# A change to a kernel

A Trainium2 kernel in Tile for eight cores. Each change is traced through the code before it is run; then its result is given, and at the end why.

## The inputs

From the reference program:

~~~python
D_MODEL = 2048
BATCH = 1
SEQ = 256
DEPTH = 1
GLA_HEADS = 4
GLA_DK = D_MODEL // 8
GLA_DV = D_MODEL // 4
GLA_KEY = GLA_HEADS * GLA_DK
GLA_VAL = GLA_HEADS * GLA_DV
GLA_GATE_RANK = 16
GLA_TAU = 16.0
GLA_CHUNK = 64
HY_WIDTH = D_MODEL
HY_ORDER = 2
HY_SHORT = 3
HY_EMB = 33
HY_FILTER_HIDDEN = 64
HY_FAST_DECAY = 0.3
HY_SLOW_DECAY = 1.5
HY_DECAY_TARGET = 1e-2
HY_FILTER_OUT = HY_ORDER * 2 * HY_WIDTH
N_BRANCH = 2
D_FF = 4 * D_MODEL
LN_EPS = 1e-5
DEEPNORM_ALPHA = (2 * DEPTH) ** 0.25
DEEPNORM_BETA = (8 * DEPTH) ** -0.25
IN_SPLIT_SIZES = (GLA_KEY, GLA_KEY, GLA_VAL, GLA_VAL, GLA_GATE_RANK, GLA_GATE_RANK, 3 * HY_WIDTH, N_BRANCH * D_MODEL)
IN_WIDTH = sum(IN_SPLIT_SIZES)
kernel_name = 'hybrid_gla_hyena_deepnorm_block'
~~~

The reference program's inputs, by name, type and shape, before any split over the cores:

~~~text
x: bfloat16 [1, 256, 2048]
w_in: bfloat16 [1, 2048, 16416]
gla_wa2_f: bfloat16 [1, 16, 1024]
gla_ba_f: bfloat16 [1, 1024]
gla_wa2_b: bfloat16 [1, 16, 1024]
gla_ba_b: bfloat16 [1, 1024]
gla_norm_g: bfloat16 [1, 2048]
w_gla_o: bfloat16 [1, 2048, 2048]
hy_conv_w: bfloat16 [1, 3, 6144]
hy_conv_b: bfloat16 [1, 6144]
hy_w1: bfloat16 [1, 33, 64]
hy_b1: bfloat16 [1, 64]
hy_w2: bfloat16 [1, 64, 64]
hy_b2: bfloat16 [1, 64]
hy_w3: bfloat16 [1, 64, 64]
hy_b3: bfloat16 [1, 64]
hy_w4: bfloat16 [1, 64, 8192]
hy_b4: bfloat16 [1, 8192]
hy_freq: bfloat16 [1, 64]
hy_skip: bfloat16 [1, 2, 2048]
w_hy_o: bfloat16 [1, 2048, 2048]
w_out: bfloat16 [1, 2048, 2048]
ln1_g: bfloat16 [1, 2048]
ln1_b: bfloat16 [1, 2048]
w_ff1: bfloat16 [1, 2048, 8192]
w_ff2: bfloat16 [1, 8192, 2048]
ln2_g: bfloat16 [1, 2048]
ln2_b: bfloat16 [1, 2048]
~~~

## The kernel

This version passes the check below.

~~~python
import math
import numpy as np
import ml_dtypes
import concourse.bass as bass
from concourse import mybir
BF = mybir.dt.bfloat16
F32 = mybir.dt.float32
U16 = mybir.dt.uint16
ALU = mybir.AluOpType
AF = mybir.ActivationFunctionType
ENG = mybir.EngineType
G8 = [list(range(8))]
CORES = ("core_a", "core_b", "hbm")
EPS = 1e-5
ALPHA = 2.0 ** 0.25
def input_shard_spec():
    return {
        "gla_norm_g": (None, CORES),
        "w_gla_o": (None, None, CORES),
        "w_hy_o": (None, None, CORES),
        "w_out": (None, CORES, None),
        "w_ff1": (None, None, CORES),
        "w_ff2": (None, CORES, None),
        "hy_skip": (None, None, CORES),
    }
def _consts():
    n = np.arange(256, dtype=np.float64)
    f = np.arange(256, dtype=np.float64)
    ang = 2 * np.pi * np.outer(n, f + 0.5) / 512.0
    C, S = np.cos(ang), np.sin(ang)
    cols = []
    for M in (C, S):
        cols.append(M.reshape(2, 128, 256).transpose(1, 0, 2).reshape(128, 512))
    p = np.arange(128)
    W = np.zeros((128, 136))
    W[p, 8 + 8 * (p % 16)] = 1
    cols.append(W)
    cols.append(((p[:, None] // 8) == (p[None] // 8)).astype(np.float64))
    cols.append((p[None] >= p[:, None]).astype(np.float64))
    E8 = np.zeros((128, 128))
    E8[p % 8, p] = 1
    cols.append(E8)
    for M in (C.T, S.T):
        cols.append(M.reshape(2, 128, 256).transpose(1, 0, 2).reshape(128, 512))
    base = np.concatenate(cols, 1).astype(ml_dtypes.bfloat16)
    L = 256
    t = np.linspace(0.0, 1.0, L, dtype=np.float32)[:, None]
    bands = 16
    fb = np.linspace(1e-4, bands - 1, bands, dtype=np.float32)
    wpos = (np.float32(2.0 * math.pi) * np.arange(L, dtype=np.float32) / np.float32(L)).astype(np.float32)
    a = wpos[:, None] * fb[None]
    emb = np.concatenate([t, np.cos(a), -np.sin(a)], -1).astype(np.float32)
    mn, mx = math.log(1e-2) / 1.5, math.log(1e-2) / 0.3
    deltas = np.abs(np.linspace(mn, mx, 2048, dtype=np.float32))
    dec = np.exp(-t * deltas[None])
    dec2 = np.stack([dec, dec], 1)
    dec2[0, 1, :] = 0.0
    dec2 = dec2.reshape(2, 128, 2, 2048).transpose(1, 0, 2, 3).reshape(128, 4, 2048)
    rest, parts = np.ascontiguousarray(emb.T), []
    for _ in range(3):
        parts.append(rest.astype(ml_dtypes.bfloat16))
        rest = rest - parts[-1].astype(np.float32)
    return (np.eye(128).astype(ml_dtypes.bfloat16), base, np.concatenate(parts, 0),
            np.ascontiguousarray(dec2).astype(ml_dtypes.bfloat16))
def kernel(tc, ins, outs):
    nc = tc.nc
    eye_np, base_np, embT_np, dec_np = _consts()
    NB = base_np.shape[1]
    eye_d = nc.inline_tensor(eye_np, name="cst_eye")
    base_d = nc.inline_tensor(base_np, name="cst_base")
    emb_d = nc.inline_tensor(embT_np, name="cst_emb")
    dec_d = nc.inline_tensor(dec_np, name="cst_dec")
    out = outs[0]
    pools = []
    def P(cm):
        pools.append(cm)
        return cm.__enter__()
    cp = P(tc.sbuf_pool(name="cp", bufs=1))
    wp = P(tc.sbuf_pool(name="wp", bufs=9))
    sp0 = P(tc.sbuf_pool(name="sp", bufs=1))
    class _SP:
        nb = {"t512": 6, "t1024": 12, "t2048": 7, "t4096": 3}
        def tile(self, shape, dt, name, tag=None):
            b = math.prod(shape[1:]) * (2 if dt == BF else 4)
            tag = f"t{b}"
            if tag not in self.nb:
                return sp0.tile(shape, dt, name=name)
            return sp0.tile(shape, dt, name=name, tag=tag, bufs=self.nb[tag])
    sp = _SP()
    bp = P(tc.sbuf_pool(name="bp", bufs=3))
    wk = sp
    ps = P(tc.psum_pool(name="ps", bufs=6))
    ps2 = P(tc.psum_pool(name="ps2", bufs=2))
    def mm(o, l, r, st, sp_):
        nc.tensor.matmul(o, l, r, start=st, stop=sp_)
    order = tc.manual_schedule(engines={ENG.PE, ENG.SP})
    order.__enter__()
    warm = cp.tile([1, 2], F32, name="warm")
    nc.gpsimd.memset(warm[:], 0.0)
    h3 = cp.tile([65, 256], BF, name="h3")
    nc.gpsimd.memset(h3[64:65, :], 1.0)
    aft = cp.tile([33, 256], BF, name="aft")
    nc.gpsimd.memset(aft[32:33, :], 1.0)
    wa2 = cp.tile([33, 2, 128], BF, name="wa2")
    nc.gpsimd.memset(wa2[:], 0.0)
    dmy = cp.tile([128, 256], BF, name="dmy")
    nc.vector.memset(dmy[:], 0.0)
    ident = cp.tile([128, 128], BF, name="ident")
    nc.scalar.dma_start(out=ident[:], in_=eye_d[:, :])
    xd = ins["x"]
    xn = wp.tile([128, 2, 2048], BF, name="xn", tag="w8")
    def load_x(c):
        nc.sync.dma_start(out=xn[:, :, c * 512:(c + 1) * 512],
                          in_=xd[0].rearrange("(m p) c -> p m c", p=128)[:, :, c * 512:(c + 1) * 512])
    w_in_v = ins["w_in"][0].rearrange("(k p) c -> p k c", p=128)
    def load(name, src, shape, gate=None):
        w = wp.tile(shape, BF, name=name, tag="w8")
        flat = w[:].rearrange("p a b -> p (a b)")
        if gate is not None:
            nc.vector.tensor_copy(flat[0:1, 0:2], gate)
        nc.sync.dma_start(out=w[:], in_=src)
        return w
    def load_part(w, src, k0, k1, gate=None):
        if gate is not None:
            nc.vector.tensor_copy(w[0:1, k0, 0:2], gate)
        nc.sync.dma_start(out=w[:, k0:k1, :], in_=src[:, k0:k1, :])
    def load_w(name, start, gate=None):
        return load(name, w_in_v[:, :, bass.ds(start, 256)], [128, 16, 256], gate)
    load_x(0)
    load_x(1)
    pid = nc.partition_id()
    c256 = pid * 256
    c128 = pid * 128
    pair = (pid // 2) * 2
    w_hv = wp.tile([128, 16, 256], BF, name="w_hv", tag="w8")
    for c in range(4):
        nc.sync.dma_start(out=w_hv[:, c * 4:c * 4 + 4, :], in_=w_in_v[:, c * 4:c * 4 + 4, bass.ds(c256 + 6176, 256)])
        if c < 2:
            load_x(c + 2)
    w_hx1 = wp.tile([128, 16, 256], BF, name="w_hx1", tag="w8")
    for k0 in (0, 8):
        nc.sync.dma_start(out=w_hx1[:, k0:k0 + 8, :], in_=w_in_v[:, k0:k0 + 8, bass.ds(c256 + 8224, 256)])
    w23b = cp.tile([64, 2, 64], BF, name="w23b")
    nc.sync.dma_start(out=w23b[:, 0, :], in_=ins["hy_w2"][0])
    nc.sync.dma_start(out=w23b[:, 1, :], in_=ins["hy_w3"][0])
    wg = cp.tile([128, 16, 32], BF, name="wg")
    nc.sync.dma_start(out=wg[:], in_=w_in_v[:, :, 6144:6176])
    w4a = cp.tile([65, 4, 256], BF, name="w4a")
    nc.sync.dma_start(out=w4a[0:64, :, :], in_=ins["hy_w4"][0].rearrange("k (o c) -> k o c", o=4)[:, :, bass.ds(c256, 256)])
    nc.sync.dma_start(out=w4a[64:65, :, :], in_=ins["hy_b4"].rearrange("k (o c) -> k o c", o=4)[:, :, bass.ds(c256, 256)])
    dec = cp.tile([128, 4, 256], BF, name="dec")
    nc.sync.dma_start(out=dec[:], in_=dec_d[:, :, bass.ds(c256, 256)])
    skp = cp.tile([1, 2, 256], BF, name="skp")
    nc.sync.dma_start(out=skp[:], in_=ins["hy_skip"][:, :, :])
    cst = cp.tile([128, NB], BF, name="cst")
    nc.sync.dma_start(out=cst[:, 0:NB - 1024], in_=base_d[:, 0:NB - 1024])
    w_hx2 = wp.tile([128, 16, 256], BF, name="w_hx2", tag="w8")
    for k0 in (0, 8):
        nc.sync.dma_start(out=w_hx2[:, k0:k0 + 8, :], in_=w_in_v[:, k0:k0 + 8, bass.ds(c256 + 10272, 256)])
    w_qk = wp.tile([128, 16, 256], BF, name="w_qk", tag="w8")
    nc.sync.dma_start(out=w_qk[:, :, 0:128], in_=w_in_v[:, :, bass.ds(c128, 128)])
    nc.sync.dma_start(out=w_qk[:, :, 128:256], in_=w_in_v[:, :, bass.ds(c128 + 1024, 128)])
    nc.sync.dma_start(out=cst[:, NB - 1024:NB], in_=base_d[:, NB - 1024:NB])
    w_v = load_w("w_v", c256 + 2048)
    w_r = load_w("w_r", c256 + 4096)
    w_g1 = load_w("w_g1", c256 + 14368)
    w_g0 = load_w("w_g0", c256 + 12320)
    nc.scalar.activation(warm[:, 1:2], warm[:, 0:1], AF.Sin)
    o_ = 0
    Cd = cst[:, o_:o_ + 512].rearrange("p (k f) -> p k f", k=2); o_ += 512
    Sd = cst[:, o_:o_ + 512].rearrange("p (k f) -> p k f", k=2); o_ += 512
    iC = cst[:, NB - 1024:NB - 512].rearrange("p (k f) -> p k f", k=2)
    iS = cst[:, NB - 512:NB].rearrange("p (k f) -> p k f", k=2)
    Wsel = cst[:, o_:o_ + 136]; o_ += 136
    Gs = cst[:, o_:o_ + 128]; o_ += 128
    msk = cst[:, o_:o_ + 128]; o_ += 128
    E8 = cst[0:8, o_:o_ + 128]; o_ += 128
    pr2 = cp.tile([13, 256], BF, name="pr2")
    nc.gpsimd.dma_start(out=pr2[0:9, :], in_=ins["hy_conv_w"][0].rearrange("k (s c) -> (k s) c", s=3)[:, bass.ds(c256, 256)])
    nc.gpsimd.dma_start(out=pr2[9:12, :], in_=ins["hy_conv_b"].rearrange("o (s c) -> (o s) c", s=3)[:, bass.ds(c256, 256)])
    nc.gpsimd.dma_start(out=pr2[12:13, :], in_=ins["gla_norm_g"][:, :])
    pr1 = cp.tile([4, 64], BF, name="pr1")
    for i, nme in enumerate(("hy_b1", "hy_b2", "hy_b3", "hy_freq")):
        nc.gpsimd.dma_start(out=pr1[i:i + 1, :], in_=ins[nme][:, :])
    nc.gpsimd.dma_start(out=wa2[0:16, 0, :], in_=ins["gla_wa2_f"][0][:, bass.ds(c128, 128)])
    nc.gpsimd.dma_start(out=wa2[16:32, 1, :], in_=ins["gla_wa2_b"][0][:, bass.ds(c128, 128)])
    nc.gpsimd.dma_start(out=wa2[32:33, 0, :], in_=ins["gla_ba_f"][:, bass.ds(c128, 128)])
    nc.gpsimd.dma_start(out=wa2[32:33, 1, :], in_=ins["gla_ba_b"][:, bass.ds(c128, 128)])
    w_ho = load("w_ho", ins["w_hy_o"][0].rearrange("(k p) c -> p k c", p=128), [128, 16, 256])
    w_go = wp.tile([128, 16, 256], BF, name="w_go", tag="w8")
    go_v = ins["w_gla_o"][0].rearrange("(k p) c -> p k c", p=128)
    w_f1 = [None] * 4
    w_f2 = [None] * 4
    f1_v = ins["w_ff1"][0].rearrange("(k p) c -> p k c", p=128)
    def load_f1(i, gate, k0=0, k1=16):
        if k0 == 0:
            w_f1[i] = wp.tile([128, 16, 256], BF, name=f"w_f1_{i}", tag="w8")
        load_part(w_f1[i], f1_v[:, :, i * 256:(i + 1) * 256], k0, k1, gate)
    def load_f2(i, gate):
        w_f2[i] = load(f"w_f2_{i}", ins["w_ff2"][0].rearrange("(k p) c -> p k c", p=128)[:, 2 * i:2 * i + 2, :], [128, 2, 2048], gate)
    FREE_RED = ("ff0",)
    rcv_cols = {"mx0": 2048, "h0": 2048, "mx1": 2048, "h1": 2048, "ff0": 2048, "fin0": 2048, "ff1a": 1024, "ff1b": 512, "ff1c": 512, "fin1": 2048}
    rcv = {n: bp.tile([128, 8, 512], BF, name=f"{n}_all", tag="b8") for n in ("AT", "yh", "yg")}
    rcv["ss"] = cp.tile([128, 8, 2], F32, name="ss_all")
    for n, c in rcv_cols.items():
        rcv[n] = cp.tile([128, 8, 256] if n[0] in "h" or n[:3] == "fin" or n in FREE_RED else [128, c], BF, name=f"{n}_rcv")
    slots = {n: i for i, n in enumerate(rcv)}
    coll = tc.collective(replica_groups=G8, shared_outs=[t[:] for t in rcv.values()], sems=len(rcv) + 1)
    cc = coll.__enter__()
    def coll_run(names, srcs, **kw):
        incs = [cc.remote_dma_broadcast_einops(rcv[n][:], src[:], remote_sem=cc.sems[slots[n]], **kw) for n, src in zip(names, srcs)]
        for n, inc in zip(names, incs):
            cc.wait_inc(cc.sems[slots[n]], inc, acquire=[rcv[n][:]])
        return [rcv[n] for n in names]
    AG = dict(repeat="R p f -> S p R f")
    A2A = dict(rearrange="R (S a) c -> S (R a) c")
    A2AQ = dict(rearrange="R (S a) (q c) -> S (a q) R c", sizes=dict(q=8))
    xT = cp.tile([128, 16, 256], BF, name="xT")
    def x_tr(kg):
        pt = ps2.tile([128, 4, 256], BF, name="pt", tag="tr")
        for kk in range(4):
            for m in range(2):
                k = kg * 4 + kk
                nc.tensor.transpose(pt[:, kk, m * 128:(m + 1) * 128], xn[:, m, k * 128:(k + 1) * 128], ident[:])
        nc.vector.tensor_copy(xT[:, kg * 4:kg * 4 + 4, :], pt[:])
    w1b = cp.tile([99, 64], BF, name="w1b")
    embT = cp.tile([99, 256], BF, name="embT")
    def load_small():
        for i in range(3):
            nc.scalar.dma_start(out=w1b[i * 33:(i + 1) * 33, :], in_=ins["hy_w1"][0])
        nc.scalar.dma_start(out=embT[:], in_=emb_d[:, :])
    load_small()
    w23f = cp.tile([64, 2, 64], F32, name="w23f")
    fb = cp.tile([64, 4], F32, name="fb")
    frq = cp.tile([64, 1], F32, name="frq")
    fbb = cp.tile([64, 3], F32, name="fbb")
    def small_prep():
        pt = ps.tile([64, 4], BF, name="ptp1", tag="acc")
        nc.tensor.transpose(pt[:], pr1[:], ident[0:4, 0:4])
        nc.vector.tensor_copy(fb[:], pt[:])
        nc.vector.tensor_scalar(frq[:], fb[:, 3:4], 1.0 / (2 * math.pi), None, ALU.mult)
        nc.vector.tensor_scalar(fbb[:], fb[:, 0:3], frq[:], None, ALU.mult)
        nc.gpsimd.tensor_copy(w23f[:], w23b[:])
    MAGIC = 12582912.0
    hcur = [embT]
    def mlp(li):
        lw = w1b[:] if li == 0 else w23f[:, li - 1, :]
        pf = ps.tile([64, 256], F32, name="pf", tag="acc")
        mm(pf[:], lw, hcur[0][:], True, True)
        zc = wk.tile([64, 256], F32, name="zc")
        nc.vector.tensor_scalar(zc[:], pf[:], frq[:], fbb[:, li:li + 1], ALU.mult, ALU.add)
        rc = wk.tile([64, 256], F32, name="rc")
        nc.vector.tensor_scalar(rc[:], zc[:], MAGIC, MAGIC, ALU.add, ALU.subtract)
        nc.vector.tensor_tensor(rc[:], zc[:], rc[:], ALU.subtract)
        if li < 2:
            hn = wk.tile([64, 256], F32, name=f"hn{li}")
            nc.scalar.activation(hn[:], rc[:], AF.Sin, scale=6.283185)
            hcur[0] = hn
        else:
            nc.scalar.activation(h3[0:64, :], rc[:], AF.Sin, scale=6.283185)
    def proj_ct(w, p, ct, k0=0, k1=16):
        for k in range(k0, k1):
            mm(p, w[:, k, ct * 128:(ct + 1) * 128], xT[:, k, :], k == 0, k == 15)
    def acc(name, shape=(128, 2, 256)):
        return ps.tile(list(shape), F32, name=name, tag="acc")
    ub = [sp.tile([128, 2, 256], BF, name=f"ub{s}") for s in range(3)]
    uf = [sp.tile([128, 2, 256], F32, name=f"u{s}") for s in range(3)]
    prm = cp.tile([128, 2, 13], F32, name="prm")
    ng = cp.tile([128, 2], F32, name="ng")
    def sconv(p, s, ct):
        u, ubs = uf[s], ub[s]
        nc.scalar.activation(u[:, ct, :], p[:], AF.Identity, bias=prm[:, ct, 9 + s:10 + s], scale=prm[:, ct, 3 + s:4 + s])
        nc.vector.scalar_tensor_tensor(u[:, ct, 1:256], p[:, 0:255], prm[:, ct, s:s + 1], u[:, ct, 1:256], ALU.mult, ALU.add)
        nc.vector.scalar_tensor_tensor(ubs[:, ct, 0:255], p[:, 1:256], prm[:, ct, 6 + s:7 + s], u[:, ct, 0:255], ALU.mult, ALU.add)
        nc.gpsimd.tensor_copy(ubs[:, ct, 255:256], u[:, ct, 255:256])
    def hy_proj(w, s, ct):
        p = acc("phx", (128, 256))
        proj_ct(w, p[:], ct)
        sconv(p, s, ct)
    def to_tok(src, name):
        pt = ps2.tile([128, 2, 256], BF, name="ptt", tag="tr")
        for ct in range(2):
            for m in range(2):
                nc.tensor.transpose(pt[:, m, ct * 128:(ct + 1) * 128], src[:, ct, m * 128:(m + 1) * 128], ident[:])
        d = sp.tile([128, 2, 256], BF, name=name)
        nc.vector.tensor_copy(d[:], pt[:])
        return d
    pw = acc("pwarm", (128, 256))
    def pe_warm(n):
        for _ in range(n):
            mm(pw[:], dmy[:, 0:128], dmy[:], True, True)
    pe_warm(12)
    x_tr(0)
    pe_warm(2)
    x_tr(1)
    pe_warm(3)
    phv = [acc("phv", (128, 256)) for _ in range(2)]
    for c in range(4):
        for ct in range(2):
            proj_ct(w_hv, phv[ct][:], ct, c * 4, c * 4 + 4)
        if c < 2:
            x_tr(c + 2)
        if c == 2:
            pt = ps.tile([128, 2, 16], BF, name="ptp2", tag="acc")
            for i in range(2):
                nc.tensor.transpose(pt[:, i, 0:13], pr2[:, i * 128:(i + 1) * 128], ident[0:13, 0:13])
            nc.vector.tensor_copy(prm[:], pt[:, :, 0:13])
            nc.vector.tensor_scalar(ng[:], prm[:, :, 12], 0.5, None, ALU.mult)
    small_prep()
    phx1 = [acc("phx", (128, 256)) for _ in range(2)]
    proj_ct(w_hx1, phx1[0][:], 0, 0, 4)
    mlp(0)
    sconv(phv[0], 0, 0)
    sconv(phv[1], 0, 1)
    proj_ct(w_hx1, phx1[0][:], 0, 4, 8)
    proj_ct(w_hx1, phx1[1][:], 1, 0, 8)
    proj_ct(w_hx1, phx1[0][:], 0, 8, 12)
    mlp(1)
    proj_ct(w_hx1, phx1[0][:], 0, 12, 16)
    sconv(phx1[0], 1, 0)
    pg = acc("pg", (128, 2, 32))
    for m in range(2):
        for k in range(16):
            mm(pg[:, m, :], xT[:, k, m * 128:(m + 1) * 128], wg[:, k, :], k == 0, k == 15)
    gsb = cp.tile([128, 2, 32], BF, name="gsb")
    nc.scalar.copy(gsb[:], pg[:])
    proj_ct(w_hx1, phx1[1][:], 1, 8, 16)
    mlp(2)
    sconv(phx1[1], 1, 1)
    pt = ps2.tile([32, 2, 128], BF, name="ptg", tag="tr")
    for m in range(2):
        nc.tensor.transpose(pt[:, m, :], gsb[:, m, :], ident[:])
    nc.scalar.copy(aft[0:32, :], pt[:].rearrange("p m t -> p (m t)"))
    zt = to_tok(ub[0], "zt0")
    la = sp.tile([128, 2, 256], F32, name="la")
    ab = sp.tile([128, 2, 256], F32, name="ab")
    pz = acc("pz")
    for d in range(2):
        mm(pz[:, d, :], wa2[:, d, :], aft[:], True, True)
    nc.scalar.activation(ab[:], pz[:], AF.Abs)
    nc.vector.tensor_scalar(la[:], pz[:], 0.0, None, ALU.min)
    nc.scalar.activation(warm[:, 1:2], h3[0:1, 0:1], AF.Exp)
    seg = tc.manual_schedule(engines={ENG.Activation, ENG.DVE})
    seg.__enter__()
    phx2 = [acc("phx", (128, 256))]
    proj_ct(w_hx2, phx2[0][:], 0)
    hd = sp.tile([128, 2, 4, 256], BF, name="hd")
    for nt in range(2):
        for o in range(2):
            pf = acc("pf2")
            mm(pf[:], h3[:, nt * 128:(nt + 1) * 128], w4a[:, 2 * o:2 * o + 2, :], True, True)
            nc.vector.tensor_tensor(hd[:, nt, 2 * o:2 * o + 2, :], pf[:], dec[:, 2 * nt:2 * nt + 2, :], ALU.mult)
    hdv = hd[:].rearrange("p n (o d) c -> p n o d c", d=2)
    nc.vector.tensor_tensor(hdv[0:1, 0, :, 0, :], hdv[0:1, 0, :, 0, :], skp[:], ALU.add)
    hs = sp.tile([128, 2, 2, 256], BF, name="hs")
    hm = sp.tile([128, 2, 2, 256], BF, name="hm")
    for nt in range(2):
        nc.vector.tensor_tensor(hs[:, nt], hdv[:, nt, :, 0, :], hdv[:, nt, :, 1, :], ALU.add)
    sconv(phx2[0], 2, 0)
    for nt in range(2):
        nc.vector.tensor_tensor(hm[:, nt], hdv[:, nt, :, 0, :], hdv[:, nt, :, 1, :], ALU.subtract)
    nc.scalar.activation(ab[:], ab[:], AF.Exp, scale=-1.0)
    nc.scalar.activation(ab[:], ab[:], AF.Ln, bias=1.0)
    phx2.append(acc("phx", (128, 256)))
    proj_ct(w_hx2, phx2[1][:], 1)
    def dft_mm(zt):
        pr_ = acc("pzr")
        pi_ = acc("pzi")
        zr = wk.tile([128, 2, 256], BF, name="zr")
        zi = wk.tile([128, 2, 256], BF, name="zi")
        for p_, M, z in ((pr_, Cd, zr), (pi_, Sd, zi)):
            for ft in range(2):
                for tt in range(2):
                    mm(p_[:, ft, :], M[:, tt, ft * 128:(ft + 1) * 128], zt[:, tt, :], tt == 0, tt == 1)
            nc.scalar.copy(z[:], p_[:])
        return zr, zi
    z0 = dft_mm(zt)
    sconv(phx2[1], 2, 1)
    Hr = sp.tile([128, 2, 2, 256], BF, name="Hr")
    Hi = sp.tile([128, 2, 2, 256], BF, name="Hi")
    for M, src, dst in ((Cd, hs, Hr), (Sd, hm, Hi)):
        for ft in range(2):
            pf = acc("pfH")
            for nt in range(2):
                mm(pf[:], M[:, nt, ft * 128:(ft + 1) * 128], src[:, nt], nt == 0, nt == 1)
            if dst is Hr:
                nc.scalar.mul(dst[:, :, ft, :], pf[:], 1.0 / 256.0)
            else:
                nc.vector.tensor_scalar(dst[:, :, ft, :], pf[:], 1.0 / 256.0, None, ALU.mult)
    def dft(z, o):
        zr, zi = z
        hr, hi = Hr[:, o], Hi[:, o]
        t = [wk.tile([128, 2, 256], BF, name=f"cm{i}") for i in range(4)]
        nc.vector.tensor_tensor(t[0][:], zr[:], hr, ALU.mult)
        nc.vector.tensor_tensor(t[2][:], zr[:], hi, ALU.mult)
        nc.vector.tensor_tensor(t[1][:], zi[:], hi, ALU.mult)
        nc.vector.tensor_tensor(t[3][:], zi[:], hr, ALU.mult)
        A = wk.tile([128, 2, 256], BF, name="cA")
        B = wk.tile([128, 2, 256], BF, name="cB")
        nc.vector.tensor_tensor(A[:], t[0][:], t[1][:], ALU.subtract)
        nc.vector.tensor_tensor(B[:], t[2][:], t[3][:], ALU.add)
        return A, B
    A, B = dft(z0, 0)
    nc.vector.tensor_tensor(la[:], la[:], ab[:], ALU.subtract)
    onesf = cp.tile([128, 256], F32, name="onesf")
    nc.gpsimd.memset(onesf[:], 1.0)
    cc_ = sp.tile([128, 2, 256], F32, name="cc_")
    for d in range(2):
        nc.vector.tensor_tensor_scan(cc_[:, d, :], onesf[:], la[:, d, :], 0.0, ALU.mult, ALU.add)
    nc.scalar.activation(warm[:, 1:2], ab[0:1, 0, 0:1], AF.Exp)
    pq = acc("pq", (128, 256))
    proj_ct(w_qk, pq[:], 0)
    qb = sp.tile([128, 256], BF, name="qb")
    nc.scalar.mul(qb[:], pq[:], 1.0 / 16)
    sB = cp.tile([128, 2], F32, name="sB")
    nc.vector.tensor_copy(sB[:], cc_[:, :, 127])
    nc.vector.tensor_tensor(cc_[:, 1], cc_[:, 1], la[:, 1], ALU.subtract)
    ccv = cc_[:].rearrange("p d (h t) -> p (d h) t", h=2)
    Dv = sp.tile([128, 4, 128], F32, name="Dv")
    nc.vector.tensor_tensor(Dv[:], ccv, ccv[:, :, 63:64].to_broadcast([128, 4, 128]), ALU.subtract)
    Ep = sp.tile([128, 2, 256], BF, name="Ep")
    Em = sp.tile([128, 2, 256], BF, name="Em")
    Dvv = Dv[:].rearrange("p (d h) t -> p d (h t)", d=2)
    nc.scalar.activation(Ep[:], Dvv, AF.Exp, scale=1.0 / 16)
    nc.scalar.activation(Em[:], Dvv, AF.Exp, scale=-1.0 / 16)
    S12 = cp.tile([128, 2, 2], F32, name="S12")
    nc.vector.tensor_tensor(S12[:, 0], cc_[:, :, 191], sB[:], ALU.subtract)
    nc.vector.tensor_tensor(S12[:, 1], sB[:], cc_[:, :, 63], ALU.subtract)
    nc.scalar.activation(S12[:], S12[:], AF.Exp, scale=1.0 / 16)
    x1t = to_tok(ub[1], "x1t")
    pk = acc("pk", (128, 256))
    proj_ct(w_qk, pk[:], 1)
    kb = sp.tile([128, 256], BF, name="kb")
    nc.scalar.copy(kb[:], pk[:])
    py = acc("py")
    for tt in range(2):
        i = 0
        for M, src in ((iC, A), (iS, B)):
            for ft in range(2):
                mm(py[:, tt, :], M[:, ft, tt * 128:(tt + 1) * 128], src[:, ft, :], i == 0, i == 3)
                i += 1
    zt1 = sp.tile([128, 2, 256], BF, name="zt1")
    nc.vector.tensor_tensor(zt1[:], py[:], x1t[:], ALU.mult)
    qt = [sp.tile([128, 256], BF, name=f"qt{d}") for d in range(2)]
    kt = [sp.tile([128, 256], BF, name=f"kt{d}") for d in range(2)]
    nc.vector.tensor_tensor(qt[0][:], qb[:], Ep[:, 0], ALU.mult)
    nc.vector.tensor_tensor(qt[1][:], qb[:], Em[:, 1], ALU.mult)
    nc.vector.tensor_tensor(kt[0][:], kb[:], Em[:, 0], ALU.mult)
    nc.vector.tensor_tensor(kt[1][:], kb[:], Ep[:, 1], ALU.mult)
    qx = sp.tile([128, 2, 128], BF, name="qx")
    kx = sp.tile([128, 2, 128], BF, name="kx")
    nc.vector.tensor_scalar(qx[:, 0, :], qt[0][:, 128:256], S12[:, 0, 0:1], None, ALU.mult)
    nc.vector.tensor_scalar(kx[:, 0, :], kt[0][:, 0:128], S12[:, 1, 0:1], None, ALU.mult)
    nc.vector.tensor_scalar(qx[:, 1, :], qt[1][:, 0:128], S12[:, 1, 1:2], None, ALU.mult)
    nc.vector.tensor_scalar(kx[:, 1, :], kt[1][:, 128:256], S12[:, 0, 1:2], None, ALU.mult)
    pv = acc("pv")
    vb = sp.tile([128, 2, 256], BF, name="vb")
    def proj_v(m):
        for k in range(16):
            mm(pv[:, m, :], xT[:, k, m * 128:(m + 1) * 128], w_v[:, k, :], k == 0, k == 15)
    rt = sp.tile([128, 2, 256], F32, name="rt")
    rs_ = sp.tile([128, 2, 256], F32, name="rs_")
    def proj_r(ct):
        pr = acc("pr", (128, 256))
        proj_ct(w_r, pr[:], ct)
        nc.scalar.activation(rt[:, ct, :], pr[:], AF.Tanh, scale=0.5)
        nc.vector.scalar_tensor_tensor(rs_[:, ct, :], rt[:, ct, :], 1.0, pr[:], ALU.add, ALU.mult)
        nc.vector.tensor_scalar(rs_[:, ct, :], rs_[:, ct, :], ng[:, ct:ct + 1], None, ALU.mult)
    proj_v(0)
    z1 = dft_mm(zt1)
    pA = acc("pA", (128, 2, 2, 128))
    for d in range(2):
        for a in range(2):
            mm(pA[:, d, a, :], kt[d][:, a * 128:(a + 1) * 128], qt[d][:, a * 128:(a + 1) * 128], True, True)
    pX = acc("pX", (128, 2, 128))
    for d in range(2):
        mm(pX[:, d, :], kx[:, d, :], qx[:, d, :], True, True)
    ATp = sp.tile([128, 512], BF, name="ATp")
    for a in range(2):
        dg = ATp[:, a * 384:a * 384 + 128]
        nc.vector.tensor_copy(dg, pA[:, 1, a, :])
        nc.vector.copy_predicated(dg, msk.bitcast(U16), pA[:, 0, a, :])
    nc.scalar.copy(ATp[:, 128:256], pX[:, 0, :])
    nc.scalar.copy(ATp[:, 256:384], pX[:, 1, :])
    (AT_all,) = coll_run(["AT"], [ATp], **AG)
    load_part(w_go, go_v, 0, 8, ATp[0:1, 510:512])
    A, B = dft(z1, 1)
    proj_r(0)
    proj_v(1)
    nc.scalar.copy(vb[:], pv[:])
    py = acc("py2")
    for ct in range(2):
        i = 0
        for M, src in ((iC, A), (iS, B)):
            for ft in range(2):
                mm(py[:, ct, :], src[:, ft, ct * 128:(ct + 1) * 128], M[:, ft, :], i == 0, i == 3)
                i += 1
    yh = sp.tile([128, 512], BF, name="yh")
    nc.vector.tensor_tensor(yh[:].rearrange("p (a b) -> p a b", a=2), py[:], ub[2][:], ALU.mult)
    (yh_all,) = coll_run(["yh"], [yh], **AG)
    AT = sp.tile([128, 2, 256], BF, name="AT")
    atv = AT_all[:, bass.ds(pair, 2), :]
    nc.vector.tensor_tensor(AT[:].rearrange("p a b -> p (a b)"), atv[:, 0, :], atv[:, 1, :], ALU.add)
    proj_r(1)
    ones = cp.tile([128, 128], BF, name="ones")
    nc.gpsimd.memset(ones[:], 1.0)
    po = acc("po")
    for dv in range(2):
        for a in range(2):
            mm(po[:, dv, :], vb[:, a, dv * 128:(dv + 1) * 128], AT[:, a, :], a == 0, a == 1)
    osq = sp.tile([128, 2, 256], BF, name="osq")
    nc.scalar.activation(osq[:], po[:], AF.Square)
    ygm = sp.tile([128, 512], BF, name="ygm")
    nc.vector.tensor_tensor(ygm[:].rearrange("p (a b) -> p a b", a=2), rs_[:], po[:], ALU.mult)
    seg.__exit__(None, None, None)
    gg = [sp.tile([128, 2, 256], F32, name=f"gg{i}") for i in range(2)]
    pgls = {}
    def gate_logits(i, w, h, cts=(0, 1)):
        if 0 in cts:
            pgls[i] = acc("pgl", (128, 2, 128))
        p = pgls[i]
        for ct in cts:
            for k in range(16):
                mm(p[:, ct, :], w[:, k, ct * 128:(ct + 1) * 128], xT[:, k, h * 128:(h + 1) * 128], k == 0, k == 15)
        if 1 in cts:
            g = sp.tile([128, 2, 128], F32, name="gtanh")
            nc.scalar.activation(g[:], p[:], AF.Tanh, scale=0.5)
            nc.vector.tensor_scalar(gg[i][:, :, h * 128:(h + 1) * 128], g[:], 0.5, 0.5, ALU.mult, ALU.add)
    gate_logits(1, w_g1, 0, (0,))
    pss = acc("pss", (128, 2))
    for m in range(2):
        for dv in range(2):
            mm(pss[:, m:m + 1], osq[:, dv, m * 128:(m + 1) * 128], ones[:, 0:1], dv == 0, dv == 1)
    ssm = sp.tile([128, 2], F32, name="ssm")
    nc.vector.tensor_scalar(ssm[:], pss[:], 1.0 / 512, 0.5 * EPS, ALU.mult, ALU.add)
    ss_all, yg_all = coll_run(["ss", "yg"], [ssm, ygm], **AG)
    nhalf = cp.tile([128, 4, 2], F32, name="nhalf")
    nc.gpsimd.memset(nhalf[:], -0.5)
    rs4 = sp.tile([128, 4, 2], F32, name="rs4")
    sv = ss_all[:].rearrange("p (h e) f -> p h e f", e=2)
    nc.vector.tensor_tensor(rs4[:], sv[:, :, 0, :], sv[:, :, 1, :], ALU.add)
    dg_ = sp.tile([128, 2, 4, 128], BF, name="dg_")
    rsb = sp.tile([128, 2, 4, 128], BF, name="rsb")
    for m in range(2):
        nc.gpsimd.tensor_tensor(rs4[:, :, m], rs4[:, :, m], nhalf[:, :, m], ALU.pow)
        nc.vector.tensor_tensor(dg_[:, m], ident[:].rearrange("p (o t) -> p o t", o=1).to_broadcast([128, 4, 128]),
                                rs4[:, :, m:m + 1].to_broadcast([128, 4, 128]), ALU.mult)
    load_part(w_go, go_v, 8, 16, ygm[0:1, 510:512])
    w_ot = load("w_ot", ins["w_out"][0].rearrange("(k p) c -> p k c", p=128), [128, 2, 2048], None)
    lnp = cp.tile([8, 4, 256], BF, name="lnp")
    for i, nme in enumerate(("ln1_g", "ln1_b", "ln2_g", "ln2_b")):
        nc.sync.dma_start(out=lnp[:, i, :], in_=ins[nme].rearrange("o (b c) -> (o b) c", b=8))
    xo = cp.tile([128, 2, 256], BF, name="xo")
    for m in range(2):
        nc.sync.dma_start(out=xo[:, m, :], in_=xd[0, bass.ds(pid * 16 + m * 128, 16), :].rearrange("a (q c) -> (a q) c", q=8))
    load_f1(0, None)
    gate_logits(1, w_g1, 0, (1,))
    gate_logits(0, w_g0, 0)
    ph = acc("ph")
    def hy_out(m, cts=(0, 1)):
        t = slice(m * 128, (m + 1) * 128)
        for ct in cts:
            for k in range(16):
                o = (k % 2) * 256 + m * 128
                mm(ph[:, ct, t], w_ho[:, k, ct * 128:(ct + 1) * 128], yh_all[:, k // 2, o:o + 128], k == 0, k == 15)
    hy_out(0, (0,))
    ygv = yg_all[:].rearrange("p r (t f) -> p (r t) f", t=2)
    def rs_bcast(m):
        pb = acc("prs")
        mm(pb[:], ones[:], dg_[:, m].rearrange("p h t -> p (h t)"), True, True)
        nc.scalar.copy(rsb[:, m].rearrange("p h t -> p (h t)"), pb[:])
    def yg_scale(m):
        for h in range(4):
            v = ygv[:, 4 * h:4 * h + 4, m * 128:(m + 1) * 128]
            nc.vector.tensor_tensor(v, v, rsb[:, m, h:h + 1, :].to_broadcast([128, 4, 128]), ALU.mult)
    rs_bcast(0)
    yg_scale(0)
    hy_out(0, (1,))
    hy_out(1, (0,))
    Gf = cp.tile([128, 128], F32, name="Gf")
    nc.gpsimd.tensor_scalar(Gf[:], Gs, 1.0 / 2048, None, ALU.mult)
    Gn = cp.tile([128, 128], F32, name="Gn")
    nc.gpsimd.tensor_scalar(Gn[:], Gs, -1.0 / 2048, None, ALU.mult)
    epst = cp.tile([128, 2], F32, name="epst")
    nc.gpsimd.memset(epst[:, 0:1], 0.0)
    nc.gpsimd.memset(epst[:, 1:2], 256.0 * EPS)
    mh = sp.tile([128, 2, 256], F32, name="mh")
    mg = sp.tile([128, 2, 256], BF, name="mg")
    def merge(m, mid=None):
        t = slice(m * 128, (m + 1) * 128)
        nc.vector.tensor_tensor(mh[:, :, t], ph[:, :, t], gg[1][:, :, t], ALU.mult)
        mgf = sp.tile([128, 2, 128], F32, name="mgf")
        for ct in range(2):
            if ct and mid is not None:
                mid()
            pgo = acc("pgo", (128, 128))
            for k in range(16):
                mm(pgo[:], w_go[:, k, ct * 128:(ct + 1) * 128], ygv[:, k, t], k == 0, k == 15)
            nc.vector.tensor_tensor(mgf[:, ct], pgo[:], gg[0][:, ct, t], ALU.mult)
            nc.vector.tensor_tensor(mg[:, ct, t], mgf[:, ct], mh[:, ct, t], ALU.add)
    parts = {}
    def exchange(lhs, rhs, nk, name, widths=(4,), hook=None):
        rcvs = []
        g = 0
        for h, n in enumerate(widths):
            part = sp.tile([128, 2048 if n == 3 else n * 512], BF, name=f"{name}p{h}")[:, 0:n * 512]
            parts[name] = part
            for c in range(n):
                if hook is not None:
                    hook(g, 0)
                if c < n - 1:
                    p = acc("pmix", (128, 512))
                    for k in range(nk):
                        mm(p[:], lhs(k), rhs(k, g), k == 0, k == nk - 1)
                    (nc.scalar.copy if c % 2 else nc.vector.tensor_copy)(part[:, c * 512:(c + 1) * 512], p[:])
                else:
                    for hf in range(2):
                        if hf and hook is not None:
                            hook(g, 1)
                        p = acc("pmixh", (128, 256))
                        cs = slice(hf * 256, hf * 256 + 256)
                        for k in range(nk):
                            mm(p[:], lhs(k), rhs(k, g)[:, cs], k == 0, k == nk - 1)
                        (nc.scalar.copy if hf else nc.vector.tensor_copy)(part[:, c * 512 + hf * 256:c * 512 + hf * 256 + 256], p[:])
                g += 1
            rcvs += coll_run([name + ("" if len(widths) == 1 else "abc"[h])], [part], **A2A)
        return rcvs
    def exchange_ko(lhs, rhs, nk, name, step=2, hooks={}):
        part = sp.tile([128, 2048], BF, name=f"{name}p0")
        parts[name] = part
        pm = [acc("pmix", (128, 512)) for _ in range(4)]
        for k2 in range(nk // step):
            if k2 in hooks:
                hooks[k2]()
            for c in range(4):
                for k in range(step * k2, step * k2 + step):
                    mm(pm[c][:], lhs(k), rhs(k, c), k == 0, k == nk - 1)
                if k2 == nk // step - 1:
                    (nc.scalar.copy if c % 2 else nc.vector.tensor_copy)(part[:, c * 512:(c + 1) * 512], pm[c][:])
        return coll_run([name], [part], **(A2AQ if name in FREE_RED else A2A))
    def red_a(rcvs, resid, name):
        pre = isinstance(resid, tuple)
        prs = [acc("pred", (128, 256)) for _ in range(1)]
        pr_ = prs[0]
        q = 0
        if pre:
            for p in prs:
                for i in range(2):
                    mm(p[:], ident[:], resid[i][:], i == 0, False)
        for rcv in rcvs:
            for i in range(rcv.shape[1] // 256):
                for p in prs:
                    mm(p[:], Wsel[:, 8 - q:136 - q], rcv[:, i * 256:(i + 1) * 256], q == 0 and not pre, q == 7)
                q += 1
        s = sp.tile([128, 256], F32, name=name + "s")
        st = [sp.tile([128, 1], F32, name=f"{name}st{i}") for i in range(2)]
        if pre:
            nc.vector.scalar_tensor_tensor(s[:], pr_[:], 1.0, dmy[:], ALU.mult, ALU.add, accum_out=st[0][:])
        else:
            nc.vector.scalar_tensor_tensor(s[:], resid, ALPHA, pr_[:], ALU.mult, ALU.add, accum_out=st[0][:])
        sq = sp.tile([128, 256], F32, name=name + "sq")
        nc.scalar.activation(sq[:], pr_[:] if pre else s[:], AF.Square, accum_out=st[1][:])
        return s, st
    def red_free_a(rcvs, name):
        v = rcvs[0]
        u4 = sp.tile([128, 4, 256], F32, name=name + "u4")
        nc.vector.tensor_tensor(u4[:], v[:, 0:4, :], v[:, 4:8, :], ALU.add)
        return u4
    def red_free_b(u4, resid, name):
        nc.vector.tensor_tensor(u4[:, 0:2, :], u4[:, 0:2, :], u4[:, 2:4, :], ALU.add)
        nc.vector.tensor_tensor(u4[:, 0, :], u4[:, 0, :], u4[:, 1, :], ALU.add)
        s = sp.tile([128, 256], F32, name=name + "s")
        st = [sp.tile([128, 1], F32, name=f"{name}st{i}") for i in range(2)]
        nc.vector.scalar_tensor_tensor(s[:], resid, ALPHA, u4[:, 0, :], ALU.mult, ALU.add, accum_out=st[0][:])
        sq = sp.tile([128, 256], F32, name=name + "sq")
        nc.scalar.activation(sq[:], s[:], AF.Square, accum_out=st[1][:])
        return s, st
    def red_b(sst, gi, name):
        s, st = sst
        pst = acc("pst", (128, 2))
        pse = ps2.tile([128, 1], F32, name="pse", tag="tr")
        mm(pse[:], Gf[:], epst[:, 1:2], True, False)
        mm(pst[:, 0:1], Gf[:], st[0][:], True, True)
        mm(pst[:, 1:2], Gn[:], st[0][:], True, True)
        mm(pse[:], Gf[:], st[1][:], False, True)
        vv = sp.tile([128, 1], F32, name=name + "vv")
        nc.vector.tensor_scalar(vv[:], pst[:, 0:1], pst[:, 1:2], pse[:], ALU.mult, ALU.add)
        nc.gpsimd.tensor_tensor(vv[:], vv[:], nhalf[:, 0, 0:1], ALU.pow)
        t = sp.tile([128, 256], F32, name=name + "t")
        nc.vector.scalar_tensor_tensor(t[:], s[:], pst[:, 0:1], lnb[:, gi, :], ALU.subtract, ALU.mult)
        hb = sp.tile([128, 256], BF, name=name + "hb")
        nc.vector.scalar_tensor_tensor(hb[:], t[:], vv[:], lnb[:, gi + 1, :], ALU.mult, ALU.add)
        return (t, vv), hb
    def resid1(tv, m):
        h1r = sp.tile([128, 256], F32, name=f"h1r{m}")
        nc.vector.scalar_tensor_tensor(h1r[:], tv[0][:], tv[1][:], lnb[:, 1, :], ALU.mult, ALU.add)
        return h1r
    def split_resid(h1r):
        hi = sp.tile([128, 256], BF, name="r_hi")
        lo = sp.tile([128, 256], BF, name="r_lo")
        nc.vector.tensor_scalar(hi[:], h1r[:], ALPHA, None, ALU.mult)
        nc.vector.scalar_tensor_tensor(lo[:], h1r[:], ALPHA, hi[:], ALU.mult, ALU.subtract)
        return hi, lo
    hTs = {}
    h_alls = {}
    def h_gather(hb, m):
        pt = ps2.tile([128, 2, 128], BF, name="pth", tag="tr")
        for j in range(2):
            nc.tensor.transpose(pt[:, j, :], hb[:, j * 128:(j + 1) * 128], ident[:])
        hT = sp.tile([128, 256], BF, name=f"hT{m}")
        nc.vector.tensor_copy(hT[:].rearrange("p (j q a) -> p j q a", j=2, q=8), pt[:].rearrange("p j (a q) -> p j q a", q=8))
        hTs[m] = hT
        (h_all,) = coll_run([f"h{m}"], [hT], **AG)
        h_alls[m] = h_all
        return h_all[:].rearrange("p r (j q a) -> p j q r a", j=2, q=8)
    hid = [sp.tile([128, 8, 128], BF, name=f"hid{m}") for m in range(2)]
    def ff1(hv, m, f0, f1):
        for g in range(f0, f1, 2):
            p = acc("pff", (128, 2, 128))
            for f2 in range(2):
                ft = g + f2
                for k in range(16):
                    mm(p[:, f2, :], w_f1[ft // 2][:, k, (ft % 2) * 128:(ft % 2 + 1) * 128], hv[:, k % 2, k // 2], k == 0, k == 15)
            rl = wk.tile([128, 2, 128], BF, name="rl")
            nc.scalar.activation(rl[:], p[:], AF.Relu)
            nc.vector.tensor_tensor(hid[m][:, g:g + 2, :], rl[:], rl[:], ALU.mult)
    def finish(ob, m):
        ob = ob[:]
        fin = rcv[f"fin{m}"]
        ov = out[0, m * 128:(m + 1) * 128, :].rearrange("(r a) (q c) -> (a q) r c", r=8, q=8)
        halves = [slice(0, 128)] if m == 0 else [slice(0, 64), slice(64, 128)]
        sems = [cc.sems[slots[f"fin{m}"]], cc.sems[len(rcv)]]
        incs = [cc.remote_dma_broadcast_einops(fin[h], ob[h], remote_sem=sm, **AG) for h, sm in zip(halves, sems)]
        for h, sm, inc in zip(halves, sems, incs):
            cc.wait_inc(sm, inc, acquire=[fin[h]])
            nc.sync.dma_start(out=ov[h], in_=fin[h])
    def mix(m):
        lhs, rhs = (lambda k: mg[:, k, m * 128:(m + 1) * 128]), (lambda k, c: w_ot[:, k, c * 512:(c + 1) * 512])
        return exchange_ko(lhs, rhs, 2, f"mx{m}", 1)
    def ff2(m, widths, hook=None, hooks={}):
        lhs, rhs = (lambda k: hid[m][:, k, :]), (lambda k, c: w_f2[k // 2][:, k % 2, c * 512:(c + 1) * 512])
        return exchange(lhs, rhs, 8, f"ff{m}", widths, hook) if m else exchange_ko(lhs, rhs, 8, f"ff{m}", 2, hooks)
    merge(0)
    rs_bcast(1)
    yg_scale(1)
    gate_logits(1, w_g1, 1, (0,))
    r0 = mix(0)
    load_f1(1, parts["mx0"][0:1, 2046:2048])
    load_f1(2, None)
    gate_logits(1, w_g1, 1, (1,))
    gate_logits(0, w_g0, 1, (0,))
    lnb = cp.tile([128, 4, 256], BF, name="lnb")
    for i in range(2):
        pb = acc("pb")
        mm(pb[:], E8, lnp[:, 2 * i:2 * i + 2, :], True, True)
        nc.scalar.copy(lnb[:, 2 * i:2 * i + 2, :], pb[:])
    t0 = red_a(r0, xo[:, 0, :], "l10")
    gate_logits(0, w_g0, 1, (1,))
    n0, hb0 = red_b(t0, 0, "l10")
    hy_out(1, (1,))
    hvs = {}
    merge(1, lambda: hvs.update({0: h_gather(hb0, 0)}))
    hv0 = hvs[0]
    load_f1(3, hTs[0][0:1, 254:256])
    h1r0 = resid1(n0, 0)
    r1 = mix(1)
    for i in range(2):
        load_f2(i, parts["mx1"][0:1, 2046:2048] if i == 0 else None)
    ff1(hv0, 0, 0, 4)
    t1 = red_a(r1, xo[:, 1, :], "l11")
    ff1(hv0, 0, 4, 6)
    n1, hb1 = red_b(t1, 0, "l11")
    ff1(hv0, 0, 6, 8)
    hv1 = h_gather(hb1, 1)
    h1r1 = split_resid(resid1(n1, 1))
    load_f2(2, hTs[1][0:1, 254:256])
    load_f2(3, None)
    r2 = ff2(0, None, hooks={2: lambda: ff1(hv1, 1, 0, 4)})
    ff1(hv1, 1, 4, 6)
    ff1(hv1, 1, 6, 8)
    dve_order = tc.manual_schedule(engines={ENG.DVE})
    dve_order.__enter__()
    u4 = red_free_a(r2, "l20")
    def ln20(g, hf):
        if (g, hf) == (2, 0):
            hvs["t2"] = red_free_b(u4, h1r0[:], "l20")
        if (g, hf) == (2, 1):
            hvs["ob0"] = red_b(hvs["t2"], 2, "l20")[1]
        if (g, hf) == (3, 1):
            finish(hvs["ob0"], 0)
    r3 = ff2(1, (2, 1, 1), ln20)
    t3 = red_a(r3, h1r1, "l21")
    finish(red_b(t3, 2, "l21")[1], 1)
    dve_order.__exit__(None, None, None)
    coll.__exit__(None, None, None)
    order.__exit__(None, None, None)
    for cm in reversed(pools):
        cm.__exit__(None, None, None)
~~~

## The check

Each version is built for the chip and then run in the instruction-level simulator with its race detector on. The run must end, and the outputs must be finite and agree with the reference within bounds. A version can fail by a data race, a semaphore race, a deadlock, NaN or inf, wrong values, a read of memory that it has not written, or a refusal by the build. The simulator fills memory that was never written with NaN and refuses most reads of bytes that still belong to an earlier tile. Tile gives a tile its slot at its first write; tiles of one tag take their slots in the order in which the code first writes them, while other ready work may be reordered; a deadlock over slots is found when the kernel is built.

## Change 1, to the kernel above

~~~diff
--- before.py
+++ after.py
@@ -92,7 +92,7 @@
     ps = P(tc.psum_pool(name="ps", bufs=6))
     ps2 = P(tc.psum_pool(name="ps2", bufs=2))
     def mm(o, l, r, st, sp_):
-        nc.tensor.matmul(o, l, r, start=st, stop=sp_)
+        return nc.tensor.matmul(o, l, r, start=st, stop=sp_)
     order = tc.manual_schedule(engines={ENG.PE, ENG.SP})
     order.__enter__()
     warm = cp.tile([1, 2], F32, name="warm")
@@ -650,16 +650,20 @@
         for rcv in rcvs:
             for i in range(rcv.shape[1] // 256):
                 for p in prs:
-                    mm(p[:], Wsel[:, 8 - q:136 - q], rcv[:, i * 256:(i + 1) * 256], q == 0 and not pre, q == 7)
+                    last = mm(p[:], Wsel[:, 8 - q:136 - q], rcv[:, i * 256:(i + 1) * 256], q == 0 and not pre, q == 7)
                 q += 1
         s = sp.tile([128, 256], F32, name=name + "s")
         st = [sp.tile([128, 1], F32, name=f"{name}st{i}") for i in range(2)]
+        sq = sp.tile([128, 256], F32, name=name + "sq")
         if pre:
-            nc.vector.scalar_tensor_tensor(s[:], pr_[:], 1.0, dmy[:], ALU.mult, ALU.add, accum_out=st[0][:])
+            i0 = nc.vector.scalar_tensor_tensor(s[:], pr_[:], 1.0, dmy[:], ALU.mult, ALU.add, accum_out=st[0][:])
+            i1 = nc.scalar.activation(sq[:], pr_[:], AF.Square, accum_out=st[1][:])
+            i0, i1, last = (getattr(i, "ins", i) for i in (i0, i1, last))
+            tc.declare_no_dep(i1, i0, reason="both only read pred")
+            tc.add_manual_dep(i1, last.name, mybir.DependencyInfo(mybir.DependencyClass.Sync, mybir.DependencyReason.DATA), reason="pred is whole")
         else:
             nc.vector.scalar_tensor_tensor(s[:], resid, ALPHA, pr_[:], ALU.mult, ALU.add, accum_out=st[0][:])
-        sq = sp.tile([128, 256], F32, name=name + "sq")
-        nc.scalar.activation(sq[:], pr_[:] if pre else s[:], AF.Square, accum_out=st[1][:])
+            nc.scalar.activation(sq[:], s[:], AF.Square, accum_out=st[1][:])
         return s, st
     def red_free_a(rcvs, name):
         v = rcvs[0]
~~~

### Trace

1. The diff by hunk. Hunk 1: `mm` returns what `nc.tensor.matmul` returns. Hunk 2, in `red_a`: the result is kept as `last`; `sq` (`[128, 256]` F32, 1024 bytes, tag `t1024`) is created before the branch; on the `pre` path `i0` (VectorE) and `i1` (ScalarE) are named, `declare_no_dep(i1, i0)` removes one edge and `add_manual_dep(i1, last.name, ... Sync ...)` adds one; on the other path the Square is moved inside unchanged. No new buffer, semaphore or index appears.

2. Hunk 1. Every other caller of `mm` discards the return, so emitted matmuls do not change. This closes at once.

3. Which calls take the new path? `pre = isinstance(resid, tuple)`. `red_a(r0, xo[:, 0, :], "l10")` and the `l11` call pass access patterns. Only `red_a(r3, h1r1, "l21")` passes the tuple of `split_resid`. One execution is at stake, at the tail.

4. Is `last` the final write of `pred`? `r3` has widths 1024, 512 and 512, so the inner counts are 4, 2 and 2. The two identity matmuls come first, the first with start true. Then q=0 uses `Wsel[:, 8:136]`, q=4 uses `Wsel[:, 4:132]`, and q=7 uses `Wsel[:, 1:129]` with stop true. `prs` holds one tile, so `last` is q=7, and `last` is bound before its use. Matmuls complete in program order by the Trainium skill's TensorE page, so a ScalarE wait on q=7 covers all ten. A read of a partial sum by `i1` is closed by the manual Sync edge.

5. Does moving `sq` change slots? `s` and `sq` are both 1024 bytes a partition under `t1024`, with 12 slots. A tile takes its slot at first write, and the code still writes `s` before `sq`. The `tile()` call's place does not matter. The accumulator columns `st[0]` and `st[1]` are separate tiles with one writer each. `red_b` reads them through `mm(pst..., st[0][:])` and `mm(pse[:], Gf[:], st[1][:], ...)`, whose dependencies were not declared away.

6. Are the operands legal? `i0` has one tensor from PSUM (`pr_`) and one from SBUF (`dmy`); `i1` has one PSUM input. Outputs lie in SBUF. These are the same instructions as earlier.

7. What did the removed edge do? The two instructions write different tiles (`s` and `st[0]`; `sq` and `st[1]`), and neither writes `pr_`. Their only common bytes are `pr_[:]`: 128 partitions by 256 F32, that is 1024 bytes of one 2 KiB bank, in all four quadrants. Tile orders any two engines' accesses to the same bank of a tensor, reads included, so the earlier version made `i1` follow `i0`. `declare_no_dep(i1, i0, reason="both only read pred")` takes that edge away.

8. Does another chain still order them? `i0` waits on q=7 for its data. `i1` waits on q=7 by the manual edge. `dve_order` orders only DVE, and `order` covers PE and SP. ScalarE's last work before this, the copies of `part` in `ff2`, precedes q=7 through the exchange. Nothing in `i1` consumes `s` or `st[0]`, and nothing in `i0` consumes `sq`. Neither instruction is ordered with the other.

9. Is read with read harmless? The PSUM page of the Trainium skill says otherwise: ScalarE and VectorE on the same bank and quadrant at once collide, two reads included, with an error and mostly wrong data for the colliding readers. Both are released by the same matmul's completion, and each streams 256 elements, roughly 0.2 to 0.3 µs before fixed costs. Small differences in start cannot separate such streams dependably, so overlap is the expected schedule. The stated reason, that both only read, does not answer a bank conflict.

10. Do later uses add anything? The `pred` slot's release depends on all its accessors, and no edge in a cycle was added: `i1` waits on PE work that needs neither `i1` nor `i0`. A deadlock is closed.

11. Weighing. Values, slots and the matmul-to-Square order hold. The fault is the unordered pair `i0` and `i1` on one PSUM bank in `l21`, certain on any schedule so far as ordering goes. The remaining doubt is whether the detector treats two reads as a conflict; the check counts PSUM bank conflicts among races. The forecast is a data race on the `pred` bank.

Verdict before the run: it fails with a data race (chance of passing: 25 in 100).

### Result

The version failed with a data race.

~~~text
concourse.bass_interp.WorkerRaceCondition: Worker process crashed during simulation: 1 (exit code 1), 2 (exit code 1), 3 (exit code 1), 4 (exit code 1), 5 (exit code 1), 6 (exit code 1), 8 (exit code 1)
Worker 1 raised bass_rust.PsumBankConflict: PSUM bank conflict (core 0): DVE READ(pred_1740) and the earlier Activation READ(pred_1740) both use PSUM bank 0, partitions 0-31, and nothing orders them: the earlier instruction is Activation instruction #68 and engine DVE is only synchronized with Activation instructions through #67. Two engines may not access one 2048-byte PSUM bank within the same 32-partition quadrant at the same time, reads included and whether or not their bytes overlap (here partitions 0-127 on Activation and 0-127 on DVE): the bank is one single-ported RAM per partition and [cut]
Prior Instruction I-1756 : ACT Activation wait:S[PE_88]>=1011 out=[dt.float32@l21sq_1754_set:[[256, 128], [1, 256]], dt.float32@l21st1_1753_set:[[1, 128], [1, 1]]] in=[dt.float32@pred_1740_set:[[256, 128], [1, 256]], 0, 1, 0] func=ActivationFunctionType.Square  update:S[Activation_88]++1 layer=timed_kernel
Current Instruction I-1755 : DVE TensorScalarPtr wait:S[PE_88]>=1011 out=[dt.float32@l21s_1751_set:[[256, 128], [1, 256]], dt.float32@l21st0_1752_set:[[1, 128], [1, 1]]] in=[dt.float32@pred_1740_set:[[256, 128], [1, 256]], 1, dt.bfloat16@dmy_122_set:[[256, 128], [1, 256]]] op0=AluOpType.mult reverse0=False op1=AluOpType.add reverse1=False apply_transpose=False is_tensor_scalar_addr=False is_scalar_tensor_tensor=True is_tensor_tensor_scan=False negate_second_output=False  update:S[DVE_88]++1 layer=timed_kernel
~~~

## Trying a fix

Steps 7 to 9 found it: Activation I-1756 (#68) is `i1`, DVE I-1755 is `i0`, synchronized only through #67; both wait for PE 1011 and read pred_1740. A repair needs separate banks, so that neither read must wait for the other. The message is cut.

~~~diff
--- before.py
+++ after.py
@@ -641,5 +641,5 @@
     def red_a(rcvs, resid, name):
         pre = isinstance(resid, tuple)
-        prs = [acc("pred", (128, 256)) for _ in range(1)]
+        prs = [acc("pred", (128, 256)) for _ in range(2 if pre else 1)]
         pr_ = prs[0]
         q = 0
@@ -658,7 +658,6 @@
         if pre:
             i0 = nc.vector.scalar_tensor_tensor(s[:], pr_[:], 1.0, dmy[:], ALU.mult, ALU.add, accum_out=st[0][:])
-            i1 = nc.scalar.activation(sq[:], pr_[:], AF.Square, accum_out=st[1][:])
+            i1 = nc.scalar.activation(sq[:], prs[1][:], AF.Square, accum_out=st[1][:])
             i0, i1, last = (getattr(i, "ins", i) for i in (i0, i1, last))
-            tc.declare_no_dep(i1, i0, reason="both only read pred")
             tc.add_manual_dep(i1, last.name, mybir.DependencyInfo(mybir.DependencyClass.Sync, mybir.DependencyReason.DATA), reason="pred is whole")
         else:
~~~

The existing loops over `prs` fill two equal sums in two PSUM tiles. VectorE reads the first and ScalarE the second, so no bank is shared and no edge need be removed. `last` becomes the second sum's q=7 matmul, which `i1` needs. The new risk is slots: two `pred` tiles and `pst` need three of the six `acc` slots, and the `ff2` tiles before them have been copied out. That risk is small. Chance of passing: 92 in 100.

The patched version passed the check.

The pass confirms that the `l21` reads need no order once they use two tiles: VectorE reads `prs[0]`, ScalarE `prs[1]`. The patched version was not run on a chip. The patch cures the fault and keeps the independence of the two reads. Separate banks are needed only for that independence: the kernel before the change, with Tile's edge between the two reads, passed on one bank. It gives up a second `acc` slot and repeats ten matmuls. The kept manual edge to `last` repeats the data dependency of `i1` on its sum; no run was made without it. No other `declare_no_dep` is printed.

## Why change 1 failed

The deciding rule stands in the message and in the Trainium skill's PSUM page: two engines may not access one bank in the same 32-partition quadrant at once, reads included. Before the change, Tile's automatic same-bank edge ordered these two reads.

A chip would be harmed too when the reads overlap: the skill page measured a ScalarE read with a VectorE read raising `PSUM_COLLISION`, with mostly wrong data. The failing version on a chip: not run.

The trace in hindsight. Steps 7 to 9 decided it. Recounted: ten matmuls (two identity, eight `Wsel`), 256 F32 = 1024 bytes of a 2 KiB bank, `Wsel[:, 1:129]` at q=7, twelve `t1024` slots; all agree with the code. Step 11's clause that the check counts PSUM bank conflicts among races is not in the printed check; the message, a `PsumBankConflict` inside a `WorkerRaceCondition`, bears it out.

The first result settles the doubt in step 11, whether the detector objects to two reads: it does. It also bears out step 4, in that ScalarE waited on a PE count. Step 9's overlap estimate is a timing guess that the verdict did not need; the message asks only that nothing orders the pair. The patched version showed no second fault behind the first.

To carry over. When a change declares away a dependency between ScalarE and VectorE because both only read a PSUM tile, check that some other edge still orders them or that they touch different banks or different quadrants, since reads of one bank and quadrant conflict as well.
